# A change to a kernel

A Trainium2 kernel in raw Bass. Each change is traced through the code before it is run; then its result is given, and at the end why.

## The inputs

From the reference program:

~~~python
D_MODEL = 1024
BATCH = 1
SEQ = 1024
DEPTH = 2
DEC_BATCH = 1
DEC_SEQ = 32
PAST_LEN = 256
CHUNK = 64
N_MIXERS = 2
N_HEADS = 16
HEAD_DIM = D_MODEL // N_HEADS
PAST_CHUNKS = 8
REACH = PAST_CHUNKS * CHUNK
BAND = (PAST_CHUNKS + 1) * CHUNK
MAX_REL = 128
N_REL = 2 * MAX_REL + 1
MLP_BLOCK = 128
GMLP_WIDTH = D_MODEL
N_GROUPS = 16
GROUP_DIM = GMLP_WIDTH // N_GROUPS
D_FF = 2816
CONV_W = 3
N_A = (DEPTH + 1) // 2
N_B = DEPTH // 2
EPS = 1e-6
NEG = -1e30
kernel_name = "hybrid_chunk_band_attn_gmlp_convffn_step"
_drawn_inputs = setup_inputs
def setup_inputs(seed: int = 0) -> dict:
    key = jax.random.key(seed)
    ks = jax.random.split(key, 24)
    nrm = lambda k, shp, s: jax.random.normal(k, shp, jnp.float32) * s
    ca = min(REACH, PAST_LEN)
    return {
        "x_prompt": nrm(ks[0], (BATCH, SEQ, D_MODEL), 1.0),
        "x_sample": nrm(ks[1], (DEC_BATCH, DEC_SEQ, D_MODEL), 1.0),
        "cache_a_k": nrm(ks[2], (N_A, DEC_BATCH, ca, N_HEADS, HEAD_DIM), 1.0),
        "cache_a_v": nrm(ks[3], (N_A, DEC_BATCH, ca, N_HEADS, HEAD_DIM), 1.0),
        "state_ffn_conv": nrm(ks[4], (DEPTH, DEC_BATCH, CONV_W - 1, 2 * D_FF), 1.0),
        "ln_mix": 1.0 + nrm(ks[5], (DEPTH, D_MODEL), 0.05),
        "ln_ffn": 1.0 + nrm(ks[6], (DEPTH, D_MODEL), 0.05),
        "ln_final": 1.0 + nrm(ks[7], (D_MODEL,), 0.05),
        "a_w_qkv": nrm(ks[8], (N_A, D_MODEL, 3 * D_MODEL), D_MODEL ** -0.5),
        "a_rel_bias": nrm(ks[9], (N_A, N_HEADS, N_REL), 0.5),
        "a_w_o": nrm(ks[10], (N_A, D_MODEL, D_MODEL), D_MODEL ** -0.5),
        "b_w_in": nrm(ks[11], (N_B, D_MODEL, 2 * GMLP_WIDTH), D_MODEL ** -0.5),
        "b_v_norm": 1.0 + nrm(ks[12], (N_B, GMLP_WIDTH), 0.05),
        "b_w_s": nrm(ks[13], (N_B, N_GROUPS, MLP_BLOCK, MLP_BLOCK), MLP_BLOCK ** -0.5),
        "b_bias_s": 1.0 + nrm(ks[14], (N_B, N_GROUPS, MLP_BLOCK), 0.1),
        "b_w_out": nrm(ks[15], (N_B, GMLP_WIDTH, D_MODEL), GMLP_WIDTH ** -0.5),
        "f_w_up": nrm(ks[16], (DEPTH, D_MODEL, 2 * D_FF), D_MODEL ** -0.5),
        "f_conv_w": nrm(ks[17], (DEPTH, CONV_W, 2 * D_FF), CONV_W ** -0.5),
        "f_conv_b": nrm(ks[18], (DEPTH, 2 * D_FF), 0.02),
        "f_w_down": nrm(ks[19], (DEPTH, D_FF, D_MODEL), D_FF ** -0.5),
    }
def setup_inputs(seed=0):
    import zlib
    import numpy as np
    out = dict(_drawn_inputs(seed))
    spreads = {}
    factors = {'f_conv_b': 2.792}
    for name, (base, spread) in spreads.items():
        noise = np.random.default_rng([zlib.crc32(name.encode()), seed]).standard_normal(out[name].shape)
        drawn = base * np.exp(spread * noise) if base else spread * noise
        out[name] = __import__('jax').numpy.asarray(drawn.astype(out[name].dtype))
    for name, factor in factors.items():
        out[name] = (out[name] * factor).astype(out[name].dtype)
    return out
~~~

## The kernel

This version passes the check below. Parts that the changes do not touch are left out, as marked.

~~~python
from contextlib import ExitStack
import concourse.bass as bass
from concourse import mybir
F32 = mybir.dt.float32
F32R = mybir.dt.float32r
ALU = mybir.AluOpType
ACT = mybir.ActivationFunctionType
AX = mybir.AxisListType
P = 128
BANK = 512
EPS = 1e-6
NEG = -1e30
def build(nc, x_prompt, x_sample, cache_a_k, cache_a_v, state_ffn_conv, ln_mix, ln_ffn, ln_final,
# ... lines 14 to 17 left out
    SEQ, D = x_prompt.shape[1:]
    DEC = x_sample.shape[1]
    DEPTH = ln_mix.shape[0]
    HEADS, HD = cache_a_k.shape[3:]
    PAST = cache_a_k.shape[2]
    NREL = a_rel_bias.shape[2]
# ... lines 24 to 29 left out
    TW = SEQ + DEC
    SMP = SEQ
    AW = TW + 2 * GAP
    CH = [(0, 352), (352, 352), (704, TW - 704)]
    NCH = len(CH)
    CONV_N = [352, 352, TW + GAP - 704]
    NB = SEQ // P
    BLOCKS = [(P * b, P) for b in range(NB)] + [(SMP, DEC)]
    CK = 64
    VAR = 3 * CK
    REV = 2 * P + CK
    PAIRS = HEADS * HD // P
# ... lines 42 to 46 left out
    assert HD == CK and FT % 2 == 0 and KEEP == 512 and PAST == 2 * P and MB == P
    ctx = ExitStack()
    def sem(name):
        return ctx.enter_context(nc.semaphore(name))
    def hold(name, shape, dt=F32):
        return ctx.enter_context(nc.sbuf_tensor(name, shape, dt))
    x = hold("x", [P, KT, TW])
    gx_hi = hold("gx_hi", [P, KT, TW], F32R)
    gx_lo = hold("gx_lo", [P, KT, TW], F32R)
    rstd = hold("rstd", [P, TW])
# ... lines 57 to 63 left out
    psum = ctx.enter_context(nc.psum_tensor("psum", [P, 8, BANK], F32))
    def region(*allocs):
        with ExitStack() as local:
            return [local.enter_context(nc.sbuf_tensor(*a)) for a in allocs]
    squares = hold("squares", [P, 2, 352])
    (k_lo1,) = region(("k_lo1", [P, TW], F32R))
    total = hold("total", [P, TW])
    rs_col = hold("rs_col", [P, NB + 1])
# ... lines 72 to 89 stand in the diff
    v_tok = [v0, v1]
    probs = [(pA0, pB0), (pA1, pB1)]
    (raw1, w_hi2, w_hi3, w_lo2, w_lo3, a_gate, a_val, s_gate, h_hiA, h_hiB, h_gap, h_loA, h_loB,
     conv_t, prod, cur, tails, tails_row) = region(
        ("raw1", [P, 2048], F32), ("w_hi2", [P, 1024], F32R), ("w_hi3", [P, 1024], F32R),
        ("w_lo2", [P, 1024], F32R), ("w_lo3", [P, 1024], F32R),
        ("a_gate", [P, AW], F32), ("a_val", [P, AW], F32), ("s_gate", [P, TW + GAP], F32),
        ("h_hiA", [P, TW], F32R), ("h_hiB", [P, TW], F32R), ("h_gap", [P, -2 * TW % 256], F32), ("h_loA", [P, TW], F32R), ("h_loB", [P, TW], F32R),
# ... lines 98 to 100 left out
    final_g, y2 = region(("final_g", [P, D], F32), ("y2", [P, D], F32))
    y_tile = [raw0[:, :D], raw0[:, D:], y2[:, :]]
    vT, ws_raw, v_n, wsT, bs, gain_v, gm_t, rc_v = region(
        ("vT", [P, KT, TW], F32), ("ws_raw", [P, GROUPS, P], F32), ("v_n", [P, 2, D], F32),
# ... lines 105 to 107 left out
    bias_scratch = nc.dram_tensor("bias_scratch", [HEADS, CK, REV], F32, kind="Internal").ap()
    o_scratch = nc.dram_tensor("o_scratch", [2, PAIRS - 1, P, TW], F32R, kind="Internal").ap()
    def at_least(engine, semaphore, value):
        if not isinstance(value, int) or value > 0:
            engine.wait_ge(semaphore, value)
# ... lines 113 to 122 left out
    def linear(pe, out, hi, lo, c, norm=None, tiles=range(KT), stop=True, gated=False):
        for k in tiles:
            if norm is not None:
                pe.wait_ge(Norm.lo, norm.tiles + KT * c + k + 1)
# ... lines 127 to 137 left out
    class Norm:
# ... lines 139 to 141 left out
        hi = sem("norm_hi")
        lo = sem("norm_lo")
# ... lines 144 to 159 left out
        def act_hi(self, act, c, d):
            act.activation(chunk(gx_hi[:, d, :], c), chunk(x[:, d, :], c), ACT.Copy, scale=self.gain(d))\
                .then_inc(self.hi, 1)
        def dve_tile(self, dve, c, d):
            if self.split:
                dve.wait_ge(self.hi, self.tiles + KT * c + d + 1)
                dve.scalar_tensor_tensor(chunk(gx_lo[:, d, :], c), chunk(x[:, d, :], c), self.gain(d),
                                         chunk(gx_hi[:, d, :], c), ALU.mult, ALU.subtract).then_inc(self.lo, 1)
# ... lines 168 to 244 left out
        for rows, cut in FIRST_COLS[g]:
            dve.tensor_scalar(rs_col[rows, cut], rs_col[rows, cut], 1.0 / D, EPS, ALU.mult, ALU.add)\
                .then_inc(first_mean, 1)
    def first_roots(act, g):
        for k, (rows, cut) in enumerate(FIRST_COLS[g]):
            act.wait_ge(first_mean, FIRST_AT[g] + k + 1)
            act.activation(rs_col[rows, cut], rs_col[rows, cut], ACT.Sqrt).then_inc(first_root, 1)
    def first_inverse(dve, g):
        for k, (rows, cut) in enumerate(FIRST_COLS[g]):
            dve.wait_ge(first_root, FIRST_AT[g] + k + 1)
            dve.reciprocal(rs_col[rows, cut], rs_col[rows, cut]).then_inc(first_inv, 1)
# ... lines 256 to 260 left out
    def first_spreads(pe, g):
# ... lines 262 to 265 left out
        mm = pe.matmul(psum[:, 4, :last - a], ones[:, :], total[:, a:last], start=True, stop=True)
        if b > SEQ:
            mm = pe.matmul(psum[:, 4, SEQ - a:b - a], ones[:DEC, :], total[:DEC, SEQ:b], start=True, stop=True)
        mm.then_inc(first_spread, 1)
    def first_rstd(act, g):
        a, b = FIRST_CUT[g]
        act.wait_ge(first_spread, g + 1)
        act.activation(rstd[:, a:b], psum[:, 4, :b - a], ACT.Copy).then_inc(first_ready, 1)
    def load_half(engine, n, part):
        rows = slice(part * KT // 2, (part + 1) * KT // 2)
        raw = raw0[:, 1024 * n:1024 * (n + 1)].rearrange("p (k n) -> p k n", k=KT)[:, rows, :]
        src = qkv_unit(2 - n, 0).rearrange("(k p) n -> p k n", p=P)[:, rows, :]
        engine.dma_start(raw, src).then_inc((at_raw[n], half_in[n])[part], 16)
    def input_sp(sp):
        def block(b):
# ... lines 281 to 301 left out
    def input_act_dma(act):
        def block(b):
# ... lines 304 to 312 left out
        act.dma_start(xin[:DEC, NB, :], x_sample[0]).then_inc(x_in[NB], 16)
    def input_pool(pool):
        pool.dma_start(rel_tab[:, :], a_rel_bias[0]).then_inc(rel_in, 16)
        pool.memset(rel_rev[:, 0:P], 0.0).then_inc(rel_done, 1)
# ... lines 317 to 324 left out
        pool.tensor_tensor(w_lo[1][:, :], raw0[:, 1024:2048], w_hi[1][:, :], ALU.subtract).then_inc(at_lo, 1)
# ... lines 326 to 328 left out
        pool.dma_start(bias_scratch, rel_rev[:, None, :].to_broadcast([HEADS, CK, REV])).then_inc(rel_out, 16)
# ... lines 330 to 346 left out
    def turn_params(pe, i):
# ... lines 348 to 356 left out
        for j in range(3):
            mm = pe.transpose(psum[:, 5, n * j:n * (j + 1)], par_rows[:n, 3 * (i - 1) + 1 + j, :], ident[:n, :n])
        mm.then_inc(par_turned, 1)
    def copy_params(act, i):
# ... lines 361 to 365 left out
        act.activation(dst, src, ACT.Copy).then_inc(par_done, 1)
# ... lines 367 to 385 left out
    def input_act(act):
        def block_copy(b):
            act.wait_ge(x_turned, 2 * b + 1)
            act.activation(*turned(b, 0), ACT.Copy).then_inc(x_act, 1)
        def block(b):
# ... lines 391 to 422 left out
    def input_dve(dve):
        def block(b):
# ... lines 425 to 435 left out
        dve.tensor_scalar(rel_rev[:, P:], rel_tab[:, 2 * P - 1::-1][:, :REV - P], rel_tab[:, 2 * P:], None,
                          ALU.subtract).then_inc(rel_done, 1)
# ... lines 438 to 447 left out
        block(7)
        first_inverse(dve, 1)
        block(8)
# ... lines 451 to 465 left out
    kc_lo = sem("kc_lo")
# ... lines 467 to 475 left out
    kv_copied = sem("kv_copied")
    pv_done = sem("pv_done")
    o_hi_done = sem("o_hi_done")
    spilled = [sem(f"spilled{i}") for i in range(3)]
    o_back = [sem(f"o_back{i}") for i in range(NCH)]
    at_raw1 = [sem(f"at_raw1_{i}") for i in range(2)]
    o_out = sem("o_out")
# ... lines 483 to 489 stand in the diff
    bias_in = sem("bias_in")
    kc_in = sem("kc_in")
# ... lines 492 to 494 left out
    STEPS = NB + 1
    BURST = NCH * KT
    HEAD_ROWS = [slice(0, CK), slice(CK, P)]
    LAST, LAST_PAR = PAIRS - 1, (PAIRS - 1) % 2
    ALL = STEPS * PAIRS
    def step_of(g):
        return divmod(g, STEPS)
# ... lines 502 to 506 left out
    GROUP_BANK = [4, 5, 4]
    def groups_to(s):
        return sum(len(key_groups(j)) for j in range(s))
    T_PAIR = groups_to(STEPS)
    SCORE_TERMS = ((0, 0), (0, 1), (1, 0))
    late_keys = squares[:, :, :].rearrange("p i n -> p (i n)")
    def raw_place(t, u, c):
        if u == 1 and c:
            return squares[:, c - 1, :CH[c][1]]
        if t == 0 and u and c == 0:
            return kout[:, :, :].rearrange("p b n -> p (b n)")[:, :CH[c][1]]
# ... lines 518 to 520 left out
    def evicted(g):
        if g == 0:
            return 0, 2, NCH - 1
        if 1 <= g <= STEPS * LAST:
# ... lines 525 to 529 left out
    def high_part(act, t, u, c):
        act.wait_ge(lin_out, STEPS * t + (FIRST.index((u, c)) if t == 0 else NCH * u + c) + 1)
        act.activation(split_place(t, u, c)[0], raw_place(t, u, c), ACT.Copy).then_inc(qk_hi, 1)
    def low_part(dve, t, u, c):
        hi, lo = split_place(t, u, c)
        dve.wait_ge(qk_hi, split_count(t, u, c) + 1)
        dve.tensor_tensor(lo, raw_place(t, u, c), hi, ALU.subtract).then_inc(qk_lo, 1)
# ... lines 537 to 543 left out
    def rows_of(s):
        return P if s < NB else DEC
# ... lines 546 to 557 left out
    def extras_to(g):
        return KV_FIRST + sum(extra_at(j) is not None for j in range(g))
# ... lines 560 to 575 left out
    def split_act(act, n):
# ... lines 577 to 579 left out
        act.activation(w_hi[n % 2][:, :], raw0[:, 1024 * (n % 2):1024 * (n % 2) + 1024], ACT.Copy).then_inc(at_hi, 1)
    def split_dve(dve, n):
        dve.wait_ge(at_hi, n + 1)
        dve.tensor_tensor(w_lo[n % 2][:, :], raw0[:, 1024 * (n % 2):1024 * (n % 2) + 1024], w_hi[n % 2][:, :],
                          ALU.subtract).then_inc(at_lo, 1)
# ... lines 585 to 598 left out
    def unit_act(act, n):
        act.wait_ge(*unit_loaded(n))
        act.activation(f_hi[unit_slot(n)][:, :], unit_raw(n), ACT.Copy).then_inc(at_hi, 1)
    def unit_dve(dve, n):
        dve.wait_ge(at_hi, n + 1)
        dve.tensor_tensor(f_lo[unit_slot(n)][:, :], unit_raw(n), f_hi[unit_slot(n)][:, :],
                          ALU.subtract).then_inc(at_lo, 1)
# ... lines 606 to 627 left out
    def attention_read(engine):
        engine.wait_ge(o_out, ALL)
        engine.wait_ge(k_out, 32 * PAIRS)
        engine.wait_ge(v_out, 32 * PAIRS)
    def load_unit(sp, n_mod, count, src):
        at_least(sp, at_lo, count - 2)
# ... lines 634 to 642 left out
    def attention_sp(sp):
        load_units(sp, [QKV0])
        for t in range(LAST):
            load_units(sp, [QKV0 + 3 * t + 1, QKV0 + 3 * t + 2])
            at_least(sp, biased, B_PAIR * t)
            load_bias(sp, t + 1, (t + 1) % 2)
            load_units(sp, [QKV0 + 3 * t + 3])
        load_units(sp, range(WO + 1, UNITS))
    def attention_pool(pool):
# ... lines 652 to 660 stand in the diff
        def cache(t, src, dst, done):
            flat = src[0, 0].rearrange("(b p) h e -> p b (h e)", p=P)
            pool.dma_start(dst[:, :, :], flat[:, :, P * t:P * (t + 1)]).then_inc(done, 16)
        def store_v(t):
            pool.dma_start(new_v_prompt[0, 0].rearrange("(b p) h e -> p b (h e)", p=P)[:, :, P * t:P * (t + 1)],
                           v_tok[t % 2][:, NB - 4:NB, :]).then_inc(v_out, 16)
            pool.dma_start(new_v_sample[0, 0].rearrange("p h e -> p (h e)")[:, P * t:P * (t + 1)],
                           v_tok[t % 2][:DEC, NB, :]).then_inc(v_out, 16)
        def store_k(t):
            pool.dma_start(new_k_prompt[0, 0].rearrange("(b p) h e -> p b (h e)", p=P)[:, :, P * t:P * (t + 1)],
                           kout[:, :4, :]).then_inc(k_out, 16)
            pool.dma_start(new_k_sample[0, 0].rearrange("p h e -> p (h e)")[:, P * t:P * (t + 1)],
# ... lines 673 to 681 stand in the diff
                if O_PIECE[i][0] < CH[c][0] + CH[c][1] and CH[c][0] < O_PIECE[i][1]:
                    pool.wait_ge(spilled[i], 32 * LAST)
            for part, gx in enumerate((gx_hi, gx_lo)):
                pool.dma_start(chunk(gx[:, :LAST, :], c), chunk(o_scratch[part].rearrange("t p n -> p t n"), c))\
# ... lines 686 to 688 left out
        pool.wait_ge(kv_copied, KV_FIRST - 2)
        store_v(0)
        pool.wait_ge(kv_copied, KV_FIRST)
        store_k(0)
        for t in range(PAIRS):
            g = STEPS * t
            if t:
# ... lines 696 to 703 stand in the diff
            cache(t + 1, cache_a_k, kc, kc_in)
            spill(t, 0)
            pool.wait_ge(kv_copied, extras_to(g + 6))
            store_v(t + 1)
            spill(t, 1)
            if t == LAST - 1:
                back(0)
            pool.wait_ge(kv_copied, extras_to(g + STEPS))
            store_k(t + 1)
            if t == LAST - 1:
                back(1)
        back(2)
    def extra_pe(pe, e, par_next, bank):
        out = psum[:, bank, :]
        for j, b in enumerate(e[1:] if e[0] != "kc" else (0, 1)):
            if e[0] == "kc":
                last = pe.transpose(out[:, P * j:P * (j + 1)], kc[:, b, :], ident[:, :])
            else:
                start, n = BLOCKS[b]
                src = stage[:, start:start + n] if e[0] == "v" else late_keys[:, start - CH[1][0]:start - CH[1][0] + n]
                last = pe.transpose(out[:n, P * j:P * (j + 1)], src, ident[:, :])
        last.then_inc(kv_turned, 1)
# ... lines 726 to 732 stand in the diff
            src = out[:n, :P * m].rearrange("p (b n) -> p b n", n=P)
            dst = v_tok[par_next][:n, first:first + m, :] if e[0] == "v" else kout[:n, first - 4:first - 4 + m, :]
        act.activation(dst, src, ACT.Copy).then_inc(kv_copied, 1)
    def first_bank(o):
        return (6, 7, 5, 6, 7, 2, 3, 6, 7)[o]
    def first_pe(pe, o):
# ... lines 739 to 743 left out
        else:
            at_least(pe, lin_out, (0, 0, None, 1, 2, None, None, 4, 5)[o])
        pe.wait_ge(at_lo, u + 1)
        linear(pe, psum[:, first_bank(o), :CH[c][1]], w_hi[u % 2], w_lo[u % 2], c, norm_a if u == 0 else None)\
            .then_inc(qkv_done, 1)
    FIRST_EXTRAS = [EXTRAS[s] for s in (3, 4, 5, 7, 8)]
# ... lines 750 to 763 stand in the diff
        return C0_DONE + KT * (c - 1) + d + 1
    def wo_free(i):
        return KT if i == 0 else C0_DONE + i - 1
    def attention_pe(pe):
        for o in range(5, STEPS - 1):
# ... lines 769 to 773 left out
                pe.wait_ge(lin_out, 5)
                for n in range(3):
                    first_extra(pe, n)
# ... lines 777 to 786 stand in the diff
        def scores(g):
            t, s = step_of(g)
            own = (k_part[0][t % 2], k_part[1][t % 2])
            at_least(pe, exp_done, 2 * g)
# ... lines 791 to 805 stand in the diff
            for i in groups:
                n = turned_to(g) + i
                if i == 0:
                    pe.wait_ge(p_done, 2 * (g + 1))
                at_least(pe, t_copied, bank_free(n))
                for j, kb in enumerate(key_groups(s)[i]):
                    rows = key_rows(s, kb)
                    at = P * (kb - key_blocks(s)[0])
                    for h in range(2):
                        mm = pe.transpose(psum[:rows, GROUP_BANK[i], P * (2 * j + h):P * (2 * j + h + 1)],
                                          probs[g % 2][h][:, at:at + rows], ident[:, :])
                mm.then_inc(t_done, 1)
        def weigh(g):
# ... lines 819 to 826 stand in the diff
                for j, kb in enumerate(group):
                    rows = key_rows(s, kb)
                    for h in range(2):
                        if s == NB and kb < 2:
                            v = vc[:, kb, HEAD_ROWS[h]]
# ... lines 832 to 838 stand in the diff
        def projection(t, s):
            u, c = divmod(s, NCH)
            n = QKV0 + 3 * t + u
            pe.wait_ge(lin_out, STEPS * (t + 1) + s)
            pe.wait_ge(at_lo, n + 1)
            linear(pe, psum[:, 7, :CH[c][1]], w_hi[n % 2], w_lo[n % 2], c).then_inc(qkv_done, 1)
        def filler(d):
            n = WO + d
            if d == 0:
                pe.wait_ge(lin_out, STEPS * PAIRS)
                pe.wait_ge(o_back[0], 32)
            at_least(pe, at_added, d)
            pe.wait_ge(at_lo, n + 1)
            if d >= SHORT:
                pe.wait_ge(o_out, STEPS * LAST + 3)
            linear(pe, psum[:, 7, :CH[0][1]], w_hi[n % 2], w_lo[n % 2], 0, None,
                   range(LAST if d < SHORT else KT)).then_inc(wo_done, 1)
        def short(d):
            n = WO + WO_ROWS
            if d == 0:
                pe.wait_ge(exp_done, 2 * ALL)
                pe.wait_ge(at_lo, n + 1)
            cut = slice(P * d, P * (d + 1))
            product(pe, psum[:, d, :CH[0][1]], (w_hi[n % 2][:, cut], w_lo[n % 2][:, cut]),
                    (chunk(gx_hi[:, LAST, :], 0), chunk(gx_lo[:, LAST, :], 0)), True, True).then_inc(wo_done, 1)
        for g in range(ALL + 2):
            t, s = step_of(g)
# ... lines 866 to 873 stand in the diff
            if 1 <= g <= ALL:
                turn(g - 1, range(min(2, len(key_groups((g - 1) % STEPS)))))
            if g == ALL:
                for d in range(SHORT // 2, SHORT):
                    short(d)
            if g == 0:
                first_pe(pe, STEPS - 1)
            elif g <= STEPS * LAST:
                projection(*step_of(g - 1))
            elif t == LAST:
# ... lines 884 to 891 stand in the diff
        for i in range(2 * KT):
            n = WO + WO_ROWS + 1 + i
            c = 1 + i // KT
            if i % KT == 0:
                pe.wait_ge(o_back[c], 32)
            if i == 1:
                pe.wait_ge(o_out, ALL)
            pe.wait_ge(at_added, C0_DONE + i - 1 if i > 1 else KT)
            pe.wait_ge(at_lo, n + 1)
            out, hi, lo = psum[:, 7 - i % 2, :CH[c][1]], f_hi[unit_slot(n)], f_lo[unit_slot(n)]
            linear(pe, out, hi, lo, c, None, range(LAST), False)
            if i == 0:
                pe.wait_ge(o_out, STEPS * LAST + LAST_BLOCK[c] + 1)
            linear(pe, out, hi, lo, c, None, range(LAST, KT)).then_inc(wo_done, 1)
    def attention_act(act, norm):
# ... lines 907 to 923 left out
        def copy(g, groups):
            s = g % STEPS
            m = rows_of(s)
            for i in groups:
                group = key_groups(s)[i]
# ... lines 929 to 935 stand in the diff
            s = g % STEPS
            m, n = rows_of(s), window(s)[1]
            act.wait_ge(max_done, g + 1)
            for h in range(2):
                dst = probs[g % 2][h][:m, :n]
                if n > BANK:
                    dst = dst.rearrange("p (i n) -> p i n", i=2)
                act.activation(dst, scores_of(s, h), ACT.Exp, bias=neg_max[:m, h:h + 1],
# ... lines 944 to 959 stand in the diff
            if 1 <= g <= ALL:
                copy(g - 1, range(min(2, len(key_groups((g - 1) % STEPS)))))
            if g < ALL:
                exps(g)
            if 1 <= g <= STEPS * LAST and s % 3 == 1:
                act.wait_ge(qkv_done, STEPS * (t + 1) + s - 1)
                unit_act(act, QKV0 + 3 * t + 1 + s // 3)
            elif t == LAST and s == 1:
                act.wait_ge(qkv_done, STEPS * PAIRS)
                unit_act(act, WO + 1)
            elif t == LAST and s > 1:
                act.wait_ge(wo_done, s - 1)
                unit_act(act, WO + s)
            if g < ALL:
                copy(g - 1, third)
            if g < ALL and extra_at(g):
                act.wait_ge(kv_turned, extras_to(g) + 1)
                if s == 3:
                    at_least(act, v_out, 32 * t)
# ... lines 979 to 1014 left out
    def attention_dve(dve, norm):
        for o in range(4, STEPS - 1):
# ... lines 1017 to 1021 left out
                split_dve(dve, 2)
                low_part(dve, 0, 1, 0)
                low_part(dve, 0, 1, 1)
# ... lines 1025 to 1031 stand in the diff
            n = window(s)[1]
            dve.wait_ge(qk_done, 2 * (g + 1))
            if s == 0:
                dve.wait_ge(bias_in, 32 * (t + 1))
            if s == NB:
                part, b = psum[:DEC, 0:4:2, PAST - P:n], bias[:DEC, par, :, 0:P + DEC]
            elif n > BANK:
                part, b = psum[:, 1:4:2, n // 2 - 2 * P:n // 2], bias[:, par, :, :]
            else:
                m = min(n, 2 * P)
                part, b = psum[:, 0:4:2, n - m:n], bias[:, par, :, 2 * P - m:]
            dve.tensor_tensor(part, part, b, ALU.add).then_inc(biased, 1)
            if masked(s):
                dve.memset(psum[HEAD_ROWS[1], 0:4:2, :CK], NEG).then_inc(biased, 1)
            dve.wait_ge(biased, biased_to(g + 1))
            dve.tensor_reduce(neg_max[:rows_of(s), :], both_scores(s), AX.XY if n > BANK else AX.X, ALU.max,
# ... lines 1048 to 1058 stand in the diff
            dve.wait_ge(exp_done, 2 * (g + 1))
            dve.reciprocal(row_inv[:m, :], row_sum[:m, :]).then_inc(inv_done, 1)
            dve.wait_ge(inv_done, g + 1)
# ... lines 1062 to 1064 left out
        def add(n, c, d, bank):
            dve.wait_ge(wo_done, n + 1)
            at_least(dve, at_added, n - KT if n >= KT else 0)
            dve.tensor_tensor(chunk(x[:, d, :], c), chunk(x[:, d, :], c), psum[:, bank, :CH[c][1]], ALU.add)\
                .then_inc(at_added, 1)
        for g in range(ALL + 2):
# ... lines 1071 to 1078 stand in the diff
                unit_dve(dve, QKV0 + 3 * t + 1 + s // 3)
            elif g == ALL:
                unit_dve(dve, WO + WO_ROWS + 1)
            if g < ALL:
                scale(g)
            if t == LAST and s:
                unit_dve(dve, WO + s)
            if g == 0:
                first_out(dve, STEPS - 1)
            elif g <= STEPS * LAST:
                dve.wait_ge(qkv_done, STEPS + g)
                of, k = step_of(g - 1)
                qkv_out(dve, of + 1, *divmod(k, NCH), 7)
            elif t == LAST:
                add(s - 1, 0, s - 1, 7)
# ... lines 1094 to 1099 stand in the diff
            if i == 2 * KT - 1:
                ffn[0].split(None, dve, 0, 0)
            if i:
# ... lines 1103 to 1112 left out
    RING = 6
    WEIGHTS = 6
    class Ffn:
# ... lines 1116 to 1185 left out
        def split(self, act, dve, it, u):
# ... lines 1187 to 1189 left out
            if act is not None:
# ... lines 1191 to 1198 left out
                act.activation(shape(f_hi[slot]), self.raw_of(u), ACT.Copy).then_inc(self.w_hi, 1)
# ... lines 1200 to 1222 left out
        def pe(self, pe, banks_free, beside=lambda e, n: None):
            ring = RING
            def iteration(it, first, last):
# ... lines 1226 to 1249 left out
                for n in range(DOWN):
# ... lines 1251 to 1265 left out
                    for i in turn:
                        mm = product(pe, psum[:, n % ring, :CH[c][1]], (f_hi[2 + i][:, cut], f_lo[2 + i][:, cut]),
                                     (chunk(h_hi[i][:, :], c), chunk(h_lo[i][:, :], c)), i == turn[0], i == turn[1])
                    mm.then_inc(self.down, 1)
# ... lines 1270 to 1277 left out
        def act(self, act, next_split, beside=lambda e, n: None):
            def value_hi(done, u, c):
# ... lines 1280 to 1282 left out
                act.activation(h_hi[i][:, start:start + n], prod[:, k_par(c, i), :n], ACT.Copy).then_inc(self.h_hi, 1)
# ... lines 1284 to 1358 left out
        def dve(self, dve, next_split, beside=lambda e, n: None):
            def value_lo(done, u, c):
# ... lines 1361 to 1363 left out
                dve.tensor_tensor(h_lo[i][:, start:start + n], prod[:, k_par(c, i), :n], h_hi[i][:, start:start + n],
                                  ALU.subtract).then_inc(self.h_lo, 1)
            def iteration(it, first, last):
                done = self.done + it
                items = self.items(first)
                def evict(o):
# ... lines 1370 to 1378 left out
                    for a, b, at in self.pieces(c):
                        mm = dve.tensor_tensor(a_buf[g][:, at:at + b - a], psum[:, o % RING, a - start:b - start],
                                               rstd[:, a:b], ALU.mult)
                    mm.then_inc(self.free, 1)
                for o, (u, c) in enumerate(items):
# ... lines 1384 to 1401 left out
                    if g == 1:
# ... lines 1403 to 1405 left out
                        for a, b, at in self.pieces(c):
                            cut = slice(at - GAP, at - GAP + b - a)
                            mm = dve.tensor_tensor(prod[:, k_par(c, i), a - start:b - start],
                                                   conv_t[:, o % 2, cut.start - start:cut.stop - start],
                                                   s_gate[:, cut], ALU.mult)
                        mm.then_inc(self.prod, 1)
# ... lines 1412 to 1420 left out
                for n in range(DOWN):
# ... lines 1422 to 1427 left out
                    mm = dve.tensor_tensor(chunk(x[:, d, :], c), chunk(x[:, d, :], c), psum[:, n % RING, :CH[c][1]],
                                           ALU.add)
                    mm.then_inc(self.added, 1)
# ... lines 1431 to 1442 left out
        def pool(self, pool, region_free):
# ... lines 1444 to 1449 left out
            def iteration(it, first, last):
# ... lines 1451 to 1461 left out
                for u in range(4):
# ... lines 1463 to 1466 left out
                    pool.tensor_copy(a_buf[g][:, SEQ + GAP:SEQ + 2 * GAP], cur[:, 4:6, g, i]).then_inc(self.hist, 1)
# ... lines 1468 to 1510 left out
    def g_split(act, dve, i, u):
        if act is not None:
            act.wait_ge(g_raw, 16 * (i + 1))
            act.activation(w_hi[u][:, :].rearrange("p (k n) -> p k n", k=KT), raw_unit(u), ACT.Copy).then_inc(g_hi, 1)
        else:
            dve.wait_ge(g_hi, 2 * i + u + 1)
            dve.tensor_tensor(w_lo[u][:, :].rearrange("p (k n) -> p k n", k=KT), raw_unit(u),
                              w_hi[u][:, :].rearrange("p (k n) -> p k n", k=KT), ALU.subtract).then_inc(g_lo, 1)
# ... lines 1519 to 1527 left out
    def g_sp(sp, region_free):
# ... lines 1529 to 1546 left out
        sp.dma_start(new_gmlp_v[0, 0], v_n[:DEC, NB % 2, :]).then_inc(gv_out, 16)
# ... lines 1548 to 1568 left out
    V_BANK = [7, 6, 7]
# ... lines 1570 to 1578 left out
    def g_pe(pe, norm):
        def outputs(i, wait, norm=None, gated_tiles=False):
# ... lines 1581 to 1596 left out
        def turn_ws(groups):
            for j in groups:
                at_least(pe, ws_copied, j - 1)
                for k in range(4):
                    g = 4 * j + k
                    mm = pe.transpose(psum[:, 7 - j % 2, P * k:P * (k + 1)], ws_raw[:, g, :], ident[:, :])
                mm.then_inc(ws_turned, 1)
# ... lines 1604 to 1609 left out
        def turn(b):
# ... lines 1611 to 1616 left out
            for d in range(KT):
                mm = pe.transpose(psum[:n, 2 * (b % 2) + d // 4, P * (d % 4):P * (d % 4 + 1)],
                                  vT[:, d, start:start + n], ident[:, :])
            mm.then_inc(vt_turned, 1)
        def mix(b):
# ... lines 1622 to 1630 left out
            for d in range(KT):
                for h, half in enumerate(HEAD_ROWS):
                    mm = pe.matmul(psum[half, mix_bank(b) + d // 4, P * (d % 4):P * (d % 4) + n],
                                   v_n[:n, b % 2, P * d + HALF * h:P * d + HALF * (h + 1)], wsT[:n, 2 * d + h, :n],
                                   start=True, stop=True)
                    if d == KT - 1:
                        mm.then_inc(mix_done, 1)
        def v_sums(group):
            pe.wait_ge(v_added, NCH * (KT - 1) + group + 1)
            if group == 2:
                pe.wait_ge(v_mean, V_AT[1])
            for b in V_GROUPS[group]:
                start, n = BLOCKS[b]
                mm = pe.matmul(psum[:n, V_BANK[group], 2 * b:2 * b + 2], total[:, start:start + n], ones[:, 0:2],
                               start=True, stop=True)
            mm.then_inc(v_sum, 1)
# ... lines 1647 to 1671 left out
    def g_act(act, norm, norm_out):
        def v_roots(group):
            act.wait_ge(v_mean, V_AT[group + 1])
            for rows, cut in V_COLS[group]:
                act.activation(rc_v[rows, cut], rc_v[rows, cut], ACT.Sqrt).then_inc(v_root, 1)
# ... lines 1677 to 1703 left out
        def copy_ws(groups):
            for j in groups:
                act.wait_ge(ws_turned, j + 1)
                act.activation(wsT[:, 4 * j:4 * j + 4, :].rearrange("p g n -> p (g n)"), psum[:, 7 - j % 2, :],
                               ACT.Copy).then_inc(ws_copied, 1)
# ... lines 1709 to 1768 left out
    def g_dve(dve, norm, norm_out):
# ... lines 1770 to 1801 left out
        def turn(b):
# ... lines 1803 to 1805 left out
            for bank in range(2):
                cut = slice(BANK * bank, BANK * (bank + 1))
                mm = dve.scalar_tensor_tensor(v_n[:n, b % 2, cut], psum[:n, 2 * (b % 2) + bank, :], rc_v[:n, b:b + 1],
                                              gain_v[:n, cut], ALU.mult, ALU.mult)
            mm.then_inc(vt_copied, 1)
        def mix(b):
            start, n = BLOCKS[b]
            dve.wait_ge(mix_done, 2 * (b + 1))
            for bank in range(2):
                src = psum[:, mix_bank(b) + bank, :].rearrange("p (k n) -> p k n", n=P)[:, :, :n]
                mm = dve.tensor_tensor(vT[:, 4 * bank:4 * bank + 4, start:start + n], src,
# ... lines 1817 to 1838 left out
        def w_out_set(i, last, made=False):
            for o in range(OUT6):
# ... lines 1841 to 1844 left out
                mm = dve.tensor_tensor(tile, tile, psum[:, o:o + 1, :CH[c][1]], ALU.add)
# ... lines 1846 to 1917 left out
    Y_BANK = [6, 6, 6, 6, 0, 2, 4, 6, 0]
    Y_REUSE = {1: 0, 2: 1, 3: 2, 7: 3, 8: 4}
    def y_turn(pe, b):
        start, n = BLOCKS[b]
        before = DOWN * (DEPTH * FIT - 1)
# ... lines 1923 to 1933 left out
        for d in range(KT):
            mm = pe.transpose(psum[:n, Y_BANK[b] + d // 4, P * (d % 4):P * (d % 4 + 1)],
# ... lines 1936 to 1949 left out
    def y_block(dve, b):
# ... lines 1951 to 1957 left out
        for i in range(2):
            cut = slice(BANK * i, BANK * (i + 1))
            mm = dve.scalar_tensor_tensor(y_tile[b % 3][:n, cut], psum[:n, Y_BANK[b] + i, :], rs_col[:n, b:b + 1],
# ... lines 1961 to 2014 left out
    block = ctx.enter_context(nc.Block())
    @block.sync
    def _(sp):
# ... lines 2018 to 2031 left out
    def _(pool):
# ... lines 2033 to 2038 left out
    def _(act):
# ... lines 2040 to 2048 left out
    def _(pe):
# ... lines 2050 to 2057 left out
    def _(dve):
# ... lines 2059 to 2070 left out
def kernel(**inputs):
# ... lines 2072 to 2080 left out
    (b, seq, d), (db, dec, _) = inputs["x_prompt"].shape, inputs["x_sample"].shape
    n_a, _, past, heads, hd = inputs["cache_a_k"].shape
# ... lines 2083 to 2093 left out
~~~

## The check

Each version is built for the chip and then run in the instruction-level simulator with its race detector on. The run must end, and the outputs must be finite and agree with the reference within bounds. A version can fail by a data race, a semaphore race, a deadlock, NaN or inf, wrong values, a read of memory that it has not written, or a refusal by the build. The simulator fills memory that was never written with NaN and refuses most reads of bytes that still belong to an earlier tile. The race detector takes semaphore waits and drains, with what follows from them, as order. Queue order serves between TensorE's matmuls and transposes, except in the row-tile case below; on another engine it does not order a compute instruction's write after an earlier compute instruction's read, whatever the distance. It also counts as data races, when nothing orders them, two engines on one PSUM bank and 32-partition quadrant, reads included; two matmuls from different row tiles of one tiling mode into one bank and quadrant; and two Pool instructions in which different Q7 cores both read or both write the same 16 partitions, the cores being counted from each operand's start partition. A wait on an engine's compute instruction covers its earlier compute instructions. Most reads of SBUF or PSUM bytes last written under another tensor's name are refused, padding included.

## Change 1, to the kernel above

~~~diff
--- before.py
+++ after.py
@@ -72,18 +72,20 @@
     eps_col = hold("eps_col", [P, 1])
     xin, par_rows = region(("xin", [P, NB + 1, D], F32), ("par_rows", [P, 7, P], F32))
     UNDER_INPUT = (NB + 1) * D + 7 * P
-    (k_hi1, v0, v1, pA0, pB0, pA1, pB1, pT, o_hi, o_lo, kcT, kcT_hi, kcT_lo, under_rest,
+    O_RING = 6 * P
+    BEFORE_KOUT = TW + 2 * (NB + 1) * P + 20 * P + 2 * PAST + 2 * O_RING + 20 * P
+    assert BEFORE_KOUT >= UNDER_INPUT
+    (k_hi1, v0, v1, pA0, pB0, pA1, pB1, kcT_hi, kcT_lo, o_hi, o_lo, pT,
      kout, q_hi, q_lo, k_hi0, k_lo0, kc, vc, stage, bias, neg_max, row_sum, row_inv) = region(
         ("k_hi1", [P, TW], F32R), ("v0", [P, NB + 1, P], F32), ("v1", [P, NB + 1, P], F32),
         ("pA0", [P, 5 * P], F32), ("pB0", [P, 5 * P], F32), ("pA1", [P, 5 * P], F32), ("pB1", [P, 5 * P], F32),
-        ("pT", [P, 10 * P], F32), ("o_hi", [P, TW], F32R), ("o_lo", [P, TW], F32R),
-        ("kcT", [P, PAST], F32), ("kcT_hi", [P, PAST], F32R), ("kcT_lo", [P, PAST], F32R),
-        ("under_rest", [P, UNDER_INPUT - 3 * TW - 2 * (NB + 1) * P - 30 * P - 3 * PAST], F32),
-        ("kout", [P, 5, P], F32), ("q_hi", [P, SEQ + P], F32R), ("q_lo", [P, SEQ + P], F32R),
+        ("kcT_hi", [P, PAST], F32R), ("kcT_lo", [P, PAST], F32R),
+        ("o_hi", [P, O_RING], F32R), ("o_lo", [P, O_RING], F32R), ("pT", [P, 2, 10 * P], F32),
+        ("kout", [P, 5, P], F32), ("q_hi", [P, TW], F32R), ("q_lo", [P, TW], F32R),
         ("k_hi0", [P, TW], F32R), ("k_lo0", [P, TW], F32R), ("kc", [P, 2, P], F32), ("vc", [P, 2, P], F32),
         ("stage", [P, TW], F32), ("bias", [P, 2, 2, 2 * P], F32),
         ("neg_max", [P, 2], F32), ("row_sum", [P, 2], F32), ("row_inv", [P, 2], F32))
-    _, rel_tab, rel_rev = region(("before_rel", [P, UNDER_INPUT + 5 * P], F32), ("rel_tab", [HEADS, NREL], F32),
+    _, rel_tab, rel_rev = region(("before_rel", [P, BEFORE_KOUT + 5 * P], F32), ("rel_tab", [HEADS, NREL], F32),
                                  ("rel_rev", [HEADS, REV], F32))
     assert NREL + REV <= TW
     q_part, k_part, kcT_part = (q_hi, q_lo), ((k_hi0, k_hi1), (k_lo0, k_lo1)), (kcT_hi, kcT_lo)
@@ -483,7 +485,6 @@
     wo_done = sem("wo_done")
     at_added = sem("at_added")
     bias_zero = sem("bias_zero")
-    q_zero = sem("q_zero")
     rel_in = sem("rel_in")
     rel_done = sem("rel_done")
     rel_out = sem("rel_out")
@@ -652,9 +653,6 @@
         pool.wait_ge(first_sq, NB + 1)
         pool.wait_ge(x_act, ACT_HALVES)
         pool.wait_ge(x_dve, turned_by_dve(NB))
-        for q in q_part:
-            pool.memset(q[:, TW:].bitcast(F32), 0.0).then_inc(q_zero, 1)
-        pool.wait_ge(q_zero, 2)
         pool.memset(bias[HEAD_ROWS[0], :, :, VAR:], NEG).then_inc(bias_zero, 1)
         pool.wait_ge(bias_zero, 1)
         pool.memset(bias[HEAD_ROWS[1], :, :, :CK], 0.0).then_inc(bias_zero, 1)
@@ -673,9 +671,10 @@
                            kout[:DEC, 4, :]).then_inc(k_out, 16)
         def spill(t, i):
             a, b = O_PIECE[i]
+            at = o_slot(t, i)
             pool.wait_ge(o_out, STEPS * t + 3 * (i + 1))
             for part, o in enumerate((o_hi, o_lo)):
-                pool.dma_start(o_scratch[part, t, :, a:b], o[:, a:b]).then_inc(spilled[i], 16)
+                pool.dma_start(o_scratch[part, t, :, a:b], o[:, at:at + b - a]).then_inc(spilled[i], 16)
         def back(c):
             pool.wait_ge(qkv_done, STEPS * LAST + 6 + c + 1)
             for i in (0, 1, 2):
@@ -696,8 +695,6 @@
                 spill(t - 1, 2)
                 pool.wait_ge(pv_done, 2 * g)
                 cache(t, cache_a_v, vc, vc_in)
-            pool.wait_ge(kv_copied, extras_to(g + 3))
-            pool.tensor_tensor(kcT_lo[:, :], kcT[:, :], kcT_hi[:, :], ALU.subtract).then_inc(kc_lo, 1)
             if t == LAST:
                 break
             pool.wait_ge(kv_turned, extras_to(g + 3))
@@ -726,7 +723,6 @@
     def extra_act(act, e, par_next, bank):
         out = psum[:, bank, :]
         if e[0] == "kc":
-            act.activation(kcT[:, :], out[:, :PAST], ACT.Copy)
             dst, src = kcT_hi[:, :], out[:, :PAST]
         else:
             first, n, m = e[1], BLOCKS[e[1]][1], len(e) - 1
@@ -750,14 +746,31 @@
     def first_extra(pe, n):
         at_least(pe, kv_copied, n - 1)
         extra_pe(pe, FIRST_EXTRAS[n], 0, 4 + n % 2)
+    def weighed(g):
+        return [j for j in (g - 3, g - 2) if 0 <= j < ALL] if g % 2 else []
+    def weighed_to(g):
+        return sum(len(weighed(j)) for j in range(g))
+    def group_end(g):
+        return min(g // 2 * 2 + 2, ALL)
+    def pv_cut(g):
+        at = P * (g % 2)
+        return slice(at, at + rows_of(g % STEPS))
+    def cached_to(g):
+        return sum(STEPS * t + 2 < g for t in range(PAIRS))
     QUERY_CHUNK = {0: 0, 2: 1, 5: 2}
     assert all(P * (s + 1) <= CH[max(c for r, c in QUERY_CHUNK.items() if r <= s)][0] + 352 for s in range(NB))
     O_PIECE = [(0, 3 * P), (3 * P, 6 * P), (6 * P, TW)]
     SHORT = KT // 2
     C0_DONE = KT + SHORT
     WO_DONE = C0_DONE + 2 * KT
-    def o_place(t):
-        return (o_hi[:, :], o_lo[:, :]) if t < LAST else (gx_hi[:, LAST, :], gx_lo[:, LAST, :])
+    def o_slot(t, i):
+        return 3 * P * ((3 * t + i) % 2)
+    def o_place(t, s):
+        start, n = BLOCKS[s]
+        if t == LAST:
+            return gx_hi[:, LAST, start:start + n], gx_lo[:, LAST, start:start + n]
+        at = o_slot(t, s // 3) + P * (s % 3)
+        return o_hi[:, at:at + n], o_lo[:, at:at + n]
     def x_added(c, d):
         if c == 0:
             return (KT + d if d < SHORT else d) + 1
@@ -777,10 +790,10 @@
         pe.wait_ge(lin_out, 6)
         for n in (3, 4):
             first_extra(pe, n)
-        def score_terms(outs, block, keys, width, done):
+        def score_terms(outs, block, n, keys, width, done):
             for i, (a, b) in enumerate(SCORE_TERMS):
                 for h, rows in enumerate(HEAD_ROWS):
-                    mm = pe.matmul(outs[h], q_part[a][rows, block:block + P], keys[b][rows, width],
+                    mm = pe.matmul(outs[h], q_part[a][rows, block:block + n], keys[b][rows, width],
                                    start=(i == 0), stop=(i == len(SCORE_TERMS) - 1))
                     if done and i == len(SCORE_TERMS) - 1:
                         mm.then_inc(qk_done, 1)
@@ -791,15 +804,15 @@
             first, n = window(s)
             if s == NB:
                 pe.wait_ge(kc_lo, t + 1)
-                score_terms([psum[:, 2 * h, :PAST] for h in range(2)], SMP, kcT_part, slice(0, PAST), False)
-                score_terms([psum[:, 2 * h, PAST:n] for h in range(2)], SMP, own, slice(SMP, TW), True)
+                score_terms([psum[:DEC, 2 * h, :PAST] for h in range(2)], SMP, DEC, kcT_part, slice(0, PAST), False)
+                score_terms([psum[:DEC, 2 * h, PAST:n] for h in range(2)], SMP, DEC, own, slice(SMP, TW), True)
                 return
             if s in QUERY_CHUNK:
                 pe.wait_ge(qk_lo, split_count(t, 2, QUERY_CHUNK[s]) + 1)
             parts = 2 if n > BANK else 1
             m = n // parts
             for i in range(parts):
-                score_terms([psum[:, 2 * h + i, :m] for h in range(2)], P * s, own,
+                score_terms([psum[:, 2 * h + i, :m] for h in range(2)], P * s, P, own,
                             slice(first + m * i, first + m * (i + 1)), i == parts - 1)
         def turn(g, groups):
             t, s = step_of(g)
@@ -819,8 +832,6 @@
             t, s = step_of(g)
             m, blocks = rows_of(s), key_blocks(s)
             pe.wait_ge(t_copied, turned_to(g + 1))
-            at_least(pe, o_out, g)
-            pe.wait_ge(kv_copied, extras_to(min(g + 2, ALL)))
             if s == NB:
                 pe.wait_ge(vc_in, 16 * (t + 1))
             for i, group in enumerate(key_groups(s)):
@@ -832,7 +843,7 @@
                         else:
                             v = v_tok[t % 2][:rows, kb if s < NB else NB, HEAD_ROWS[h]]
                         at = BANK * i + P * (2 * j + h)
-                        mm = pe.matmul(psum[HEAD_ROWS[h], 6, :m], v, pT[:rows, at:at + m],
+                        mm = pe.matmul(psum[HEAD_ROWS[h], 6, pv_cut(g)], v, pT[:rows, g % 2, at:at + m],
                                        start=(kb == blocks[0]), stop=(kb == blocks[-1]))
                         if kb == blocks[-1]:
                             mm.then_inc(pv_done, 1)
@@ -866,8 +877,12 @@
             third = [2] if 1 <= g <= ALL and len(key_groups((g - 1) % STEPS)) > 2 else []
             if g < ALL:
                 scores(g)
-            if g >= 2:
-                weigh(g - 2)
+            if weighed(g):
+                at_least(pe, o_out, weighed_to(g))
+                pe.wait_ge(kv_copied, extras_to(min(g, ALL)))
+                pe.wait_ge(kc_lo, cached_to(g))
+            for j in weighed(g):
+                weigh(j)
             if g == ALL:
                 for d in range(SHORT // 2):
                     short(d)
@@ -884,8 +899,9 @@
                 filler(s - 1)
             turn(g - 1, third)
             if g < ALL and extra_at(g):
-                at_least(pe, o_out, g - 1)
+                at_least(pe, o_out, weighed_to(g + 1))
                 pe.wait_ge(kv_copied, extras_to(g))
+                at_least(pe, kc_lo, cached_to(g))
                 if s == 2:
                     pe.wait_ge(kc_in, 16 * (t + 1))
                 extra_pe(pe, extra_at(g), (t + 1) % 2, 6)
@@ -929,7 +945,7 @@
                 rows = key_rows(s, group[0])
                 act.wait_ge(t_done, turned_to(g) + i + 1)
                 dst, src = (v[:rows].rearrange("p (i n) -> p i n", n=P)[:, :2 * len(group), :m]
-                            for v in (pT[:, BANK * i:BANK * i + P * 2 * len(group)],
+                            for v in (pT[:, g % 2, BANK * i:BANK * i + P * 2 * len(group)],
                                       psum[:, GROUP_BANK[i], :P * 2 * len(group)]))
                 act.activation(dst, src, ACT.Copy).then_inc(t_copied, 1)
         def exps(g):
@@ -944,16 +960,16 @@
                                accum_out=row_sum[:m, h:h + 1]).then_inc(exp_done, 1)
         def high(g):
             t, s = step_of(g)
-            start, n = BLOCKS[s]
-            act.wait_ge(pv_done, 2 * (g + 1))
-            if 0 < t < LAST:
-                act.wait_ge(spilled[s // 3], 32 * t)
-            act.activation(o_place(t)[0][:, start:start + n], psum[:, 6, :n], ACT.Copy).then_inc(o_hi_done, 1)
+            act.wait_ge(pv_done, 2 * group_end(g))
+            piece = 3 * t + s // 3 - 2
+            if piece >= 0 and t < LAST:
+                act.wait_ge(spilled[piece % 3], 32 * (piece // 3 + 1))
+            act.activation(o_place(t, s)[0], psum[:, 6, pv_cut(g)], ACT.Copy).then_inc(o_hi_done, 1)
         for g in range(ALL + 2):
             t, s = step_of(g)
             third = [2] if 1 <= g <= ALL and len(key_groups((g - 1) % STEPS)) > 2 else []
-            if g >= 2:
-                high(g - 2)
+            for j in weighed(g):
+                high(j)
             if g == ALL:
                 act.wait_ge(wo_done, wo_free(0))
                 unit_act(act, WO + WO_ROWS + 1)
@@ -1025,7 +1041,6 @@
             elif o > 5:
                 low_part(dve, 0, 2, o - 6)
         dve.wait_ge(bias_zero, 2)
-        dve.wait_ge(q_zero, 2)
         def maxima(g):
             t, s = step_of(g)
             par = t % 2
@@ -1048,11 +1063,9 @@
                               negate=True).then_inc(max_done, 1)
         def low(g):
             t, s = step_of(g)
-            start, n = BLOCKS[s]
-            hi, lo = o_place(t)
-            dve.wait_ge(o_hi_done, g + 1)
-            dve.tensor_tensor(lo[:, start:start + n], psum[:, 6, :n], hi[:, start:start + n],
-                              ALU.subtract).then_inc(o_out, 1)
+            hi, lo = o_place(t, s)
+            dve.wait_ge(o_hi_done, group_end(g))
+            dve.tensor_tensor(lo, psum[:, 6, pv_cut(g)], hi, ALU.subtract).then_inc(o_out, 1)
         def scale(g):
             s = g % STEPS
             m, n = rows_of(s), window(s)[1]
@@ -1071,8 +1084,8 @@
             t, s = step_of(g)
             if g < ALL:
                 maxima(g)
-            if g >= 2:
-                low(g - 2)
+            for j in weighed(g):
+                low(j)
             if g and evicted(g - 1) and evicted(g - 1)[1]:
                 low_part(dve, *evicted(g - 1))
             if 1 <= g <= STEPS * LAST and s % 3 == 1:
@@ -1094,6 +1107,9 @@
             elif g == ALL:
                 for d in range(SHORT):
                     add(KT + d, 0, d, d)
+            if g < ALL and s == 2:
+                dve.wait_ge(kv_copied, extras_to(g + 1))
+                dve.tensor_tensor(kcT_lo[:, :], psum[:, 6, :PAST], kcT_hi[:, :], ALU.subtract).then_inc(kc_lo, 1)
         for i in range(2 * KT):
             if i + 1 < 2 * KT:
                 unit_dve(dve, WO + WO_ROWS + 2 + i)
~~~

### Trace

1. The hunks in order:
- Layout: `kcT` and `under_rest` go, `o_hi`/`o_lo` shrink to a 768-column ring, `pT` gains a parity dimension, `q_*` shrinks to TW, and `rel_tab` moves.
- `q_zero` and its two memsets go.
- `spill` reads ring slots.
- Pool's `kcT_lo` subtract goes, and so does ACT's `kcT` copy.
- New or changed helpers: `weighed`, `weighed_to`, `group_end`, `pv_cut`, `cached_to`, `o_slot`, `o_place`.
- Sample scores use 32 query columns.
- `weigh` runs in pairs into bank 6, halves 0:128 and 128:256.
- PE waits for extras change, `copy` and `weigh` index `pT[g % 2]`, and `high`/`low` run in pairs.
- DVE makes `kcT_lo` from bank 6 at s == 2.

2. Layout. TW=1056. BEFORE_KOUT = 1056+2304+2560+512+1536+2560 = 10528, against UNDER_INPUT = 9216+896 = 10112, so the assert holds. Offsets: k_hi1 0, v0 1056, v1 2208, probs 3360, kcT_hi 5920, kcT_lo 6176, o_hi 6432, o_lo 7200, pT 7968 to 10528, kout 10528, q_hi 11168. `before_rel` = 10528+640 = 11168, so rel_tab begins at q_hi, clear of xin. Growth is 416-192 = 224 floats, 896 bytes. The full total cannot be formed, because other holds are left out.

3. Does pT now meet live `par_rows` (9216 to 10112)? They are read by PE transposes, whose `par_turned` serves `copy_params` on ACT. ACT first writes pT at iteration 1, after a `t_done` from later PE work. The input call sites are left out; nothing printed puts a parameter transpose inside attention.

4. Pairing. `weighed(g)` is nonempty for odd g from 3 on: g=3 gives 0,1; g=5 gives 2,3; g=71 gives 68,69; g=73 gives 70,71. The loop runs to 73, so all 72 are covered once. `weighed_to(5)`=2 and `weighed_to(73)`=70 equal the earlier `low` increments.

5. Bank 6 accumulation. Does group 1's `start` destroy group 0? The start clears has_written bits in the bank's quadrants but keeps data, and group 0's last matmul was issued before. The Trainium skill's PSUM page says matmuls without the first flag add only where bits are set. Group 1 resets its own columns, and group 0 gets no further addition. Both sums survive.

6. Bank 6 collisions at g=3. PE weighs 0 and 1. ACT `high(0)` waits `pv_done` 2*group_end(0)=4, after both. DVE `low(0)` waits `o_hi_done` 2, after both highs. The next weigh waits `o_out` 2, and an extra in the same iteration waits `weighed_to(g+1)`, which includes this pair. For g=73 the values are 144 and 72. No two engines overlap.

7. The kc extra at g=9t+2: PE transposes, ACT copies to kcT_hi and increments `kv_copied`, DVE waits `extras_to(g+1)` and then reads bank 6. Who may touch the bank next? At g+1 either weigh or extra waits `kc_lo` `cached_to(9t+3)`=t+1; for t=7 neither runs at g+1, and the weigh at g=67 waits `cached_to(67)`=8. ACT's next bank-6 read follows one of those PE operations. For g=11, cached_to is 1, the previous pair; for g=12 it is 2. The DVE subtract has one PSUM and one SBUF input, which is legal. Score reads of the old kcT precede the transpose on PE; ACT's write follows `kv_turned`, DVE's follows `kv_copied`. `kc_lo` still rises once per t.

8. Does that DVE wait deadlock? PE's extra at g needs the lows of DVE iteration g, issued earlier in that same body. ACT's copy needs the transpose, plus a max and scores already made. `kc_in` 16(t+1) comes from the cache issued in Pool loop t-1 (the initial one at t=0 is left out). The wait can be met.

9. pT parity. `copy(g-1)` reuses the slot of g-3. For odd g, ACT has just run `high(g-3)`, waiting through weigh(g-2). For even g, weigh(g-3) belonged to iteration g-1 and `high` waited for it. Examples: copy(2) at g=3 follows weigh(0); copy(3) at g=4 follows weigh(1). The widest column is 1024+256=1280, within 10P. Reads `at:at+m` on `:rows` are exactly what was copied.

10. Ring. Piece q=3t+i uses slot q%2. The last piece has 288 columns of 384, and blocks 6, 7, 8 land at +0, +128, +256, as `spill` reads them. `high` waits for piece q-2: t=0,s=6 gives piece 0, `spilled[0]`>=32; t=1,s=0 gives piece 1, `spilled[1]`>=32; t=6,s=8 gives piece 18, `spilled[0]`>=224. `low` inherits this through `o_hi_done`. Could the next spill's increments meet an earlier wait? Piece q+3 is spilled only after highs of q+2, which waited for q, have led on to `o_out`. Pieces 19 and 20 are covered by `back` at 32*LAST. No mixed count.

11. Pool cycle. Pool waits `pv_done` 18t, now reached as late as PE iteration 9t+2 (t odd, 9t-1 even). Before that it has issued `spill(t-1,2)`, needed by high(9t+3), and the kc load needed at 9t+2. Spill(t,0) needs `o_out` 9t+3 and is wanted by high(9t+6); spill(t,1) needs 9t+6 and is wanted by high(9t+9). Each need is earlier than its consumer. At t=7, fillers need `back(0)`, which comes in loop t=6 and needs only piece 0 spilled and `qkv_done` 70. No cycle.

12. Later weigh against v_tok. weigh(9t-1) may run at 9t+2, while ACT's first v copy into that parity is at s=3 (9t+3), after `high(9t-1)`. vc is reloaded only after `pv_done` 18t. At t=LAST, gx tile 7 is written by high(63) at g=65, after the projection at g=63. Filler at g=68 waits `o_out` 66, reached by DVE at iteration 67.

13. End region. At g=72 `high(70)` no longer precedes `unit_act(WO+WO_ROWS+1)`. Could that unit write w_hi2 (2048 to 3072) over v1, still read by weigh(70)? `unit_slot` is left out. Slot 2 would also have DVE write w_lo2 (4096 to 5120) over pA1 while turn(71) at g=72 reads it, with only `wo_done` 8 (filler 7) ahead; the passing version would race. Slot 3 would likewise hit v1 block 8 before weigh(71). The slot must be 0 or 1, away from the region. raw1 covers k_hi1, read until scores(71), so its load follows weigh(62) on PE. Later units come after high(71) and low(71). w_lo3 over kcT_hi is written after maxima(71) has waited for those scores.

14. Sample scores. q columns 1024:1056 lie within TW and are written by the projection split, so no zero padding is read. Outputs are psum[:32]; the bias add uses `:DEC` and exp uses `:m`. `both_scores` is left out, but its paired `neg_max[:rows_of(s)]` has 32 rows. Heads use row tiles 0 and 64 but banks 0 and 2, so no row-tile clash. `turn` still reads 128 rows of probs; rows 32 on hold finite values from step g-2, wider than 288 columns, and ACT copies only `:m`. Both printed `q_zero` waits are removed.

15. No fault follows from the printed lines. The riskiest new access is the DVE read of bank 6 for kcT_lo, closed by `pe.wait_ge(kc_lo, cached_to(g))` and its twin before the extra. What remains open is the 896-byte growth and the omitted slot and call lines. The forecast is a pass.

Verdict before the run: it passes the check (chance of passing: 84 in 100).

### Result

The version passed the check.

## Why change 1 passed

A near version failed with a data race:

~~~text
PsumBankConflict: PSUM bank conflict (core 0): Activation READ(psum) and the earlier PE WRITE(psum) both use PSUM bank 6, partitions 0-31, and nothing orders them: the earlier instruction is PE instruction #398 and engine Activation is only synchronized with PE instructions through #395.
Prior Instruction I-4450 :  PE Matmult out=[dt.float32@psum_set+3200:[[4096, 64], [1, 128]]] in=[dt.float32@pT_set+1536:[[2560, 128], [1, 128]], dt.float32@v0_set+128:[[1152, 128], [1, 64]]] start_tensor_calc=False stop_tensor_calc=True tile_size=(128, 64) tile_position=(0, 0)  update:S[pv_done]++1
[cut]
~~~

From that version to this one:

~~~diff
--- before.py
+++ after.py
@@ -751,4 +751,6 @@
     def weighed_to(g):
         return sum(len(weighed(j)) for j in range(g))
+    def group_end(g):
+        return min(g // 2 * 2 + 2, ALL)
     def pv_cut(g):
         at = P * (g % 2)
@@ -959,5 +961,5 @@
         def high(g):
             t, s = step_of(g)
-            act.wait_ge(pv_done, 2 * (g + 1))
+            act.wait_ge(pv_done, 2 * group_end(g))
             piece = 3 * t + s // 3 - 2
             if piece >= 0 and t < LAST:
@@ -1063,5 +1065,5 @@
             t, s = step_of(g)
             hi, lo = o_place(t, s)
-            dve.wait_ge(o_hi_done, g + 1)
+            dve.wait_ge(o_hi_done, group_end(g))
             dve.tensor_tensor(lo, psum[:, 6, pv_cut(g)], hi, ALU.subtract).then_inc(o_out, 1)
         def scale(g):
~~~

The place most likely to break is PSUM bank 6. PE now weighs two groups back to back into it, group g at `pv_cut(g)`: columns 0:128 for even g, 128:256 for odd g. ACT and DVE then read those columns. Different columns do not separate engines: the PSUM page of the Trainium skill says to guard by bank and quadrant, not by address, and the message applies the same rule.

`act.wait_ge(pv_done, 2 * group_end(g))` keeps it right. For the first pair, `high(0)` waits for 4, which is both heads of both groups, so PE has left the bank. `dve.wait_ge(o_hi_done, group_end(g))` does the same for `low`: `low(0)` waits for 2, after both ACT reads. The next pair waits for `o_out` at `weighed_to(g)`, and an extra for `weighed_to(g + 1)`.

The near version had `2 * (g + 1)`, so `high` of an even group waited only for its own two increments. Its message shows this: ACT was synchronized through PE #395, while PE #398 wrote bank 6, partitions 0-31. The printed output offset, 3200 = 6*512 + 128, is the odd half of the bank. The partner is likely the even group's `high`, since the ACT instruction itself is not named.

On a chip. No chip run of this version is shown, and a pass in the simulator leaves that open.

The trace in hindsight. The forecast was right. Step 6 decided it: `high(0)` waits `pv_done` 4 and `low(0)` waits `o_hi_done` 2, exactly the values the near version lacked. Step 5 also holds: the second start clears bits, not data. Steps 3, 8, 13 and 14 leaned on left-out call sites, the initial kc load, `unit_slot` and `both_scores`; step 13 inferred the slot from the passing version. The pass settles those doubts for the simulator only, and shows that the 896-byte growth fits.

To carry over. When PSUM work is batched so that several groups share one bank in different columns, check that every reader on another engine waits for the last write of the whole batch, not only for its own group's.
